# A change to a kernel

A Trainium2 kernel in raw Bass. Each change is traced through the code before it is run; then its result is given, and at the end why.

## The inputs

From the reference program:

~~~python
D_MODEL = 2048
BATCH = 1
SEQ = 512
DEPTH = 2
CHUNK = 64
HEAD_DIM = 64
D_MIX = D_MODEL
A_HEADS = (D_MIX // 2) // HEAD_DIM
A_WIDTH = A_HEADS * HEAD_DIM
A_LEFT_CHUNKS = 8
A_BAND = (A_LEFT_CHUNKS + 1) * CHUNK
MAX_REL_DIST = 128
B_HEADS = (D_MIX - A_WIDTH) // HEAD_DIM
B_WIDTH = B_HEADS * HEAD_DIM
B_KV_HEADS = max(1, B_HEADS // 8)
B_KV_WIDTH = B_KV_HEADS * HEAD_DIM
B_WINDOW = 128
B_BAND_CHUNKS = max(1, B_WINDOW // CHUNK)
B_BAND = B_BAND_CHUNKS * CHUNK
ROPE_THETA = 10000.0
EPS = 1e-6
NEG = -1e30
COL_SIZES = [A_WIDTH, A_WIDTH, A_WIDTH, A_WIDTH, B_WIDTH, B_KV_WIDTH, B_KV_WIDTH, B_WIDTH]
D_IN = sum(COL_SIZES)
SPLITS = [int(v) for v in np.cumsum(COL_SIZES)[:-1]]
kernel_name = "hybrid_chunked_relbias_swa_sink_gated"
_drawn_inputs = setup_inputs
def setup_inputs(seed: int = 0) -> dict:
    key = jax.random.key(seed)
    ks = jax.random.split(key, 8)
    x = jax.random.normal(ks[0], (BATCH, SEQ, D_MODEL), jnp.float32)
    norm_g = 1.0 + 0.02 * jax.random.normal(ks[1], (DEPTH, D_MODEL), jnp.float32)
    w_in = jax.random.normal(ks[2], (DEPTH, D_MODEL, D_IN), jnp.float32) * (D_MODEL ** -0.5)
    a_rel_bias = 0.1 * jax.random.normal(ks[3], (DEPTH, A_HEADS, 2 * MAX_REL_DIST + 1), jnp.float32)
    b_sinks = 0.5 * jax.random.normal(ks[4], (DEPTH, B_HEADS), jnp.float32)
    w_out = jax.random.normal(ks[5], (DEPTH, D_MIX, D_MODEL), jnp.float32) * (D_MIX ** -0.5)
    final_norm_g = 1.0 + 0.02 * jax.random.normal(ks[6], (D_MODEL,), jnp.float32)
    return {"x": x, "norm_g": norm_g, "w_in": w_in, "a_rel_bias": a_rel_bias,
            "b_sinks": b_sinks, "w_out": w_out, "final_norm_g": final_norm_g}
def setup_inputs(seed=0):
    import zlib
    import numpy as np
    out = dict(_drawn_inputs(seed))
    spreads = {}
    factors = {'norm_g': 8.0, 'a_rel_bias': 8.0, 'b_sinks': 8.0, 'final_norm_g': 2.79}
    for name, (base, spread) in spreads.items():
        noise = np.random.default_rng([zlib.crc32(name.encode()), seed]).standard_normal(out[name].shape)
        drawn = base * np.exp(spread * noise) if base else spread * noise
        out[name] = __import__('jax').numpy.asarray(drawn.astype(out[name].dtype))
    for name, factor in factors.items():
        out[name] = (out[name] * factor).astype(out[name].dtype)
    return out
~~~

## The kernel

This version passes the check below. Parts that the changes do not touch are left out, as marked.

~~~python
from contextlib import ExitStack
import numpy as np
import concourse.bass as bass
from concourse import mybir
F32 = mybir.dt.float32
F32R = mybir.dt.float32r
ALU = mybir.AluOpType
ACT = mybir.ActivationFunctionType
P = 128
SEQ = 512
D_MODEL = 2048
DEPTH = 2
# ... lines 13 to 23 left out
KT = D_MODEL // P
QT = SEQ // P
PAIRS = A_WIDTH // P
PTS = 4
# ... lines 28 to 37 left out
V_LAYER = PAIRS + 1
# ... lines 39 to 43 left out
SUM_K = 5
# ... lines 45 to 48 left out
SUM_PLACES = 3
SUM_TURNS = tuple(len(range(p, SUM_K, SUM_PLACES)) for p in range(SUM_PLACES))
PLAIN_FIRST = (SUM_PLACES * BLOCKS, SUM_PLACES * BLOCKS + PLAIN, SUM_PLACES * BLOCKS - PLAIN)
# ... lines 52 to 61 stand in the diff
IN_TURNS = (1, 2, 2, 2, 1)
HI_AHEAD = 3
LO_AHEAD = 2
# ... lines 65 to 93 left out
def trunk(nc, xT, w, rb, sinks, gains, cos, sin, eye, flip, ext, xs, ys, out):
    with ExitStack() as ctx:
# ... lines 96 to 99 left out
        def sem(name):
            return ctx.enter_context(nc.semaphore(name))
        with nc.sbuf_tensor("strips_tables", [P, 4, SEQ], F32) as strips_tables:
            strips = strips_tables[:, 0:2, :]
            cos_sb, sin_sb = strips_tables[:, 2, :], strips_tables[:, 3, :]
        y_sum_last = sb("y_sum_last", [P, 2, 2, SEQ], F32R)
        act_hi = sb("act_hi", [P, KT, SEQ], F32R)
        act_lo = sb("act_lo", [P, KT, SEQ], F32R)
        with nc.sbuf_tensor("xy", [P, KT, SEQ], F32) as xy:
            pass
        h_sum_t = sb("h_sum_t", [P, KT, SEQ], F32R)
# ... lines 111 to 115 left out
        v_st = sb("v_st", [P, 2048], F32R)
        probs = sb("probs", [P, 2, SEQ])
        with nc.sbuf_tensor("temp", [P, 7, SEQ], F32) as temp:
            pass
        temp_r = sb("temp_r", [P, 7, SEQ], F32R)
# ... lines 121 to 143 left out
        a_v = v_st[:, 0:1024].rearrange("p (t c) -> p t c", t=QT)
        v_own = v_st[:, 0:1024].rearrange("p (g t c) -> p g t c", g=2, t=QT)
        v_shift = v_st[:, 1024:2048].rearrange("p (g t c) -> p g t c", g=2, t=QT)
# ... lines 147 to 150 left out
        pt_b = [arena[:, Q_B + part * 2 * SEQ:Q_B + (part + 1) * 2 * SEQ].rearrange("p (b c) -> p b c", b=2)
                for part in range(2)]
        k_hi2, k_lo2 = k_st[:, 0, :, :], k_st[:, 1, :, :]
        ps_proj = [bank("ps_proj0"), bank("ps_proj1")]
        ps_s2 = ctx.enter_context(nc.psum_tensor("ps_s", [P, 2, SEQ], F32))
        ps_s = [ps_s2[:, 0, :], ps_s2[:, 1, :]]
        ps_t = [bank("ps_t0"), bank("ps_t1")]
        ps_o = [bank("ps_o0"), bank("ps_o1")]
# ... lines 159 to 169 left out
        presum = sem("presum")
        in_raw = [sem(f"in_raw{i}") for i in range(len(IN_FIRST))]
        in_done = sem("in_done")
        in_wsum = sem("in_wsum")
        in_copied = sem("in_copied")
        in_summed = sem("in_summed")
# ... lines 176 to 182 stand in the diff
        y_back = sem("y_back")
        first_done = sem("first_done")
# ... lines 185 to 257 left out
        def pair_a(L, a):
            return L * (2 * PAIRS) + a
# ... lines 260 to 281 left out
        def att_a(L, a):
            return pair_a(L, a), L * V_LAYER + a, step_a(L, a)
# ... lines 284 to 329 left out
        def y_sum(part, j):
# ... lines 331 to 334 left out
            first = (2048 if i == 3 else 0) + (part * 2 + r) * SEQ
            return buf[:, first:first + SEQ]
        def sum_banks(o):
            return (ps_proj, ps_t) if o % 2 else (ps_o, ps_s)
        def left_right(b):
            return b[:, 0:SEQ // 2], b[:, SEQ // 2:SEQ]
# ... lines 341 to 359 left out
        def in_passed(eng, L, u, j):
# ... lines 361 to 363 left out
            else:
                eng.wait_ge(in_done, L * (IN_PAIRS * 7 + PTS - 1) + (u * 14 + (half * 7 + i + PTS - 14)))
        def in_banks(pair):
            x, y = (ps_proj[0], ps_proj[1]), (ps_s[1], ps_t[1])
# ... lines 368 to 385 stand in the diff
        def carry_wait(eng):
            eng.sem_inc(carried, 1)
        @block.sync
        def _(sp):
# ... lines 390 to 416 left out
            def exchange(l, o):
                for s in range(2):
# ... lines 419 to 421 left out
                    if l < LAST:
                        sp.dma_start(xs[(j - 2) * P:(j - 1) * P, :], xy[:, j - 2, :]).then_inc(x_stored, 16)
# ... lines 424 to 431 left out
            def load_out(l):
# ... lines 433 to 450 left out
                if l < LAST:
                    for j in (OUT_TILES - 2, OUT_TILES - 1):
                        sp.wait_ge(x_ready, (l + 1) * KT + j + 1)
                        sp.dma_start(xs[j * P:(j + 1) * P, :], xy[:, j, :]).then_inc(x_stored, 16)
# ... lines 455 to 466 left out
            def keep_y(L, a):
                sp.wait_ge(y_done, pair_a(L, a) + 1)
                carry_wait(sp)
                sp.dma_start(ys[bass.ds(a * P, P), :], xy[:, Y_STAGE, :]).then_inc(y_kept, 16)
            def load_chunk(n, c):
                sp.dma_start(w_raw[:, n % 2, chunk(c)], w[n][:, chunk(c)]).then_inc(w_first[n][c], 16)
            def load_x(c):
                k, n = X_FIRST[c], X_TILES[c]
                sp.dma_start(xy[:, k:k + n, :], xT[:, k:k + n, :]).then_inc(x_in[c], 16)
# ... lines 476 to 494 left out
            with sp.Fori(0, DEPTH) as L:
# ... lines 496 to 528 left out
                sp.dma_start(xy[:, 0:PAIRS - 2, :], ys.rearrange("(t p) c -> p t c", p=P)).then_inc(y_back, 16)
# ... lines 530 to 560 left out
        def _(pe):
# ... lines 562 to 567 left out
            def project(T, s, pt, ready=None, ps=None, count=None, split=None):
                ps = ps_proj[s % 2] if ps is None else ps
                for k in range(pt * KC, (pt + 1) * KC):
                    if k % KC == 0:
                        if split is None:
                            pe.wait_ge(w_lo_done, T * PTS + (s * PTS + k // KC + 1))
                        else:
                            pe.wait_ge(w_lo_second, split)
                    if ready is not None:
                        ready(k)
                    last = k == KT - 1
                    mm = product(ps[:, :], s, k, k == 0, last)
                    if last:
                        mm.then_inc(proj_done, 1)
                if count is not None:
                    mm.then_inc(count, 1)
# ... lines 584 to 627 left out
            def scores_b(L, n):
# ... lines 629 to 631 left out
                if n == 0:
                    pe.wait_ge(k_done, L * V_LAYER + V_LAYER)
# ... lines 634 to 649 left out
            def values_b(L, n):
                kv = n // E_B // 2
                if n == 0:
                    pe.wait_ge(v_done, L * V_LAYER + V_LAYER)
# ... lines 654 to 656 left out
                for j, c, keys in blocks(n):
                    v = v_own if c % 2 or c == 0 else v_shift
                    for part in range(2):
                        mm = pe.matmul(ps_o[n % 2][:, j * 256:(j + 1) * 256], v[:, kv, c // 2, :],
                                       pt_b[part][:, n % 2, j * 256:(j + 1) * 256], start=part == 0, stop=part == 1,
                                       skip_group_check=True)
                mm.then_inc(o_done, 1)
            def attend(att, p):
                g, v, e0 = att
                if p in PV_A:
                    values_a(g, v, e0, PV_A.index(p))
                if p in TURN_A:
                    turn_a(e0, TURN_A.index(p))
                if p in SCORES_A:
                    scores_a(g, v, e0, SCORES_A.index(p))
# ... lines 672 to 678 left out
            def unit(T, att):
                for s in range(4):
                    if s > 1:
                        wait_bank(T, s)
                    for pt in range(PTS):
# ... lines 684 to 687 left out
                        project(T, s, pt)
            def sum_products_in(L, pair, i, n):
                (c1, c2), (pa, pb) = in_banks(pair)
                (c11, c12), (c21, _) = left_right(c1), left_right(c2)
                (p1, p6), (p5, p7) = left_right(pa), left_right(pb)
                h_hi = [left_right(act_hi[:, 2 * n + r, :]) for r in range(2)]
# ... lines 694 to 700 stand in the diff
                            (p7, S3, t_hi[0][1], t_lo[0][1]))
                for dst, b, hi, lo in products:
                    first = n == 0 and b in (W11, S1)
                    last = n == IN_SUM_K - 1 and dst not in (c11, c12, c21)
# ... lines 705 to 708 left out
                mm.then_inc(in_done, 1)
            def plain_products_in(pair, i, j):
                (c1, c2), _ = in_banks(pair)
                first = in_place(i).start
                for r, dst in enumerate((c1[:, :], c2[:, :])):
                    for k in range(2):
                        row = 2 * IN_SUM_K + 2 * j + k
                        cols = slice(first + (2 * r + k) * P, first + (2 * r + k + 1) * P)
                        last = j == KT // 2 - IN_SUM_K - 1 and k == 1
# ... lines 718 to 722 left out
                else:
                    mm.then_inc(in_done, 1)
            def unit_sums(T, L, u, att):
                for p in range(16):
                    attend(att, p)
                    if p == TURN_V_AT:
                        turn_v(T)
                    i = p % 8
                    kind, n = IN_CHUNKS[i]
                    q = pair_in(L, u, p)
                    if i == 0:
                        pe.wait_ge(in_summed, q * 4 + 4)
                    if i == 1:
                        pe.wait_ge(rows_added, q * 2 + (2 * L + 2))
                    pe.wait_ge(w_lo_done, T * PTS + (p + 1))
                    if kind == "s":
                        sum_products_in(L, p // 8, i, n)
                    else:
                        plain_products_in(p // 8, i, n)
# ... lines 742 to 751 left out
            def mean_square(L):
                pe.wait_ge(presum, L * 2 + 2)
# ... lines 754 to 757 left out
            def mean_square_half(h):
                sources = ((acc[1], presum, LAST * 2 + 3), (sq[0], half_sq, h * 2 + 1), (sq[1], half_sq, h * 2 + 2))
                for n, (src, ready, count) in enumerate(sources):
                    pe.wait_ge(ready, count)
# ... lines 762 to 840 left out
            for _ in range(WARM):
                pe.matmul(ps_t[0][:, 0:P], rstd[:, 0:P], rstd[:, 0:P], start=True, stop=True)
            for L in range(DEPTH):
                T = tile0(L)
                for pt in range(PTS):
                    project(T, 0, pt, ps=ps_t[0], ready=lambda k: pe.wait_ge(h_lo_done, L * KT + (k + 1)),
# ... lines 847 to 859 stand in the diff
                unit(T + A_SLOTS, att_a(L, PAIRS - 1))
                phase_b(L, T)
# ... lines 862 to 864 left out
                for pt in range(PTS):
                    for s in range(2):
# ... lines 867 to 869 left out
                        project(O, s, pt, ready=y_ready if s == 0 else None,
                                count=part_done if s == 0 and pt < PTS - 1 else None)
                for s in range(2):
                    pe.wait_ge(x_ready, L * KT + (KT + s + 1))
                    for pt in range(PTS):
                        project(O + 2, s, pt)
# ... lines 876 to 888 left out
        def _(act):
            def copy(dst, src, scale=1.0):
                return nc.scalar.activation(dst, src, ACT.Copy, scale=scale)
            def split_w(T, s, c, freed=None):
                if c == 0:
                    act.wait_ge(w_in[s % 2], T * 8 + ((s - s % 2) * 8 + 16))
                if freed is not None and c < PTS - 1:
                    act.wait_ge(freed[0], freed[1] + (c + 1))
                elif c == 0 or freed is not None:
                    act.wait_ge(proj_done, T + s)
                copy(w_hi[:, s % 2, chunk(c)], w_raw[:, s % 2, chunk(c)]).then_inc(w_hi_done, 1)
            def hi_v_a(v):
                act.wait_ge(v_turned, v + 1)
                copy(v_st[:, 0:1024].rearrange("p (t r c) -> p t r c", t=QT, c=64)[:, :, 0::3, :],
                     ps_o[0][:, :].rearrange("p (t r c) -> p t r c", t=QT, c=64)).then_inc(v_hi_done, 1)
# ... lines 904 to 966 left out
            def half_out(g, h, tile):
                act.wait_ge(o_done, g * 2 + (h + 1))
                copy(xy[64 * h:64 * h + 64, tile, :], ps_o[0][64 - 64 * h:128 - 64 * h, :]).then_inc(o_half, 1)
# ... lines 970 to 977 left out
            def attend(att, p, tile, other=lambda: None):
                g, v, e0 = att
                if p - 1 in SCORES_A:
                    normalise_a(e0, SCORES_A.index(p - 1))
                if p in TURN_A:
                    hi_p(g, e0, TURN_A.index(p))
                if p not in TURN_A:
                    other()
                if p in SCORES_A:
                    exp_a(e0, SCORES_A.index(p))
                if p in TURN_A:
                    other()
                if p in HALF_OUT_AT:
                    half_out(g, HALF_OUT_AT.index(p), tile)
# ... lines 992 to 1005 left out
            def scale_h(L, first, last):
                if first == 0:
# ... lines 1008 to 1024 stand in the diff
                    act.wait_ge(y_summed, (L * SUM_K + n + 1) * 4)
                    for j in (2 * n, 2 * n + 1):
                        copy(y_sum(0, j), xy[:, j, :]).then_inc(y_sum_hi, 1)
# ... lines 1028 to 1064 left out
            def hi_in(T, L, u, j):
                i = j % 8
                kind, n = IN_CHUNKS[i]
                if kind == "s":
                    act.wait_ge(in_wsum, (pair_in(L, u, j) * IN_SUM_K + (n + 1)) * 4)
# ... lines 1070 to 1083 left out
            def unit_sums(T, L, u, att, g, first=False, last=False):
                for p in range(16):
                    def other():
                        if last and p + HI_AHEAD >= 16:
                            hi_next(tile0(L) + A_SLOTS, L, p + HI_AHEAD - 16)
                        else:
                            hi_in(T, L, u, p + HI_AHEAD)
                    if p == HALF_OUT_AT[0]:
                        act.wait_ge(h_sum_lo, (L + 1) * (2 * IN_SUM_K))
                        act.wait_ge(y_kept, L * (16 * (PAIRS - 2)) + u * 16)
                        carry_wait(act)
                    attend(att, p, Y_STAGE, other)
                    if p == 1 and first:
                        hi_h_sums(L, IN_SUM_K - 1)
                    if p == TANH_AT:
                        gate(T - 2, t_gate)
                    if p == TURN_V_AT:
                        hi_v_a(att[1])
                    if p % 8 == SUM_AT:
                        copy_p1(L, u, p)
                    if p == HI_Q_AT:
                        hi_q(lambda: act.wait_ge(proj_free, T + 1), g)
                    if p == HI_K_AT:
                        hi_k(lambda: act.wait_ge(proj_free, T + 2))
            def unit(T, L, att, nxt):
                hi_next(T, L, PTS - 1)
                for s in range(4):
                    for pt in range(PTS):
                        p = s * PTS + pt
                        attend(att, p, PAIRS - 1, lambda: split_w(T, s + 1, pt))
                        if p == TANH_AT:
                            gate(T - 2, t_gate)
                        if p == TURN_V_AT:
                            hi_v_a(att[1])
                        duties(T, L, p, nxt)
# ... lines 1119 to 1125 stand in the diff
                    if p == 11:
                        hi_k(lambda: act.wait_ge(rope_done, L * ROPES + 1))
                    if p == 12:
                        hi_q_b(L, 0, t_q)
            def phase_b(L, T, points, split):
                for point in points:
# ... lines 1132 to 1134 left out
                    if point == 1:
                        hi_v_b(L * V_LAYER + PAIRS)
                    if point in Q_AT:
                        for i in range(2):
                            hi_q_b(L, Q_AT.index(point) * 2 + 2 + i, t_queries(i))
# ... lines 1140 to 1152 left out
            def squares_first(js):
                for j in js:
                    if j >= 4:
                        act.wait_ge(acc_done[j % 2], j // 2 - 1)
                    nc.scalar.activation(sq_first(j), xy[:, j, :], ACT.Square).then_inc(sq_done, 1)
# ... lines 1158 to 1163 left out
            for L in range(DEPTH):
                T = tile0(L)
                load_table(1)
                for c in range(PTS):
# ... lines 1168 to 1173 left out
                    for k in range(c * KC, (c + 1) * KC):
                        if L < 1:
                            if k in X_FIRST:
                                act.wait_ge(x_in[X_FIRST.index(k)], 16)
                                act.sem_inc(x_ready, X_TILES[X_FIRST.index(k)])
                        act.wait_ge(x_ready, L * KT + (k + 1))
                        nc.scalar.activation(act_hi[:, k, :], xy[:, k, :], ACT.Copy,
# ... lines 1181 to 1187 left out
                    if L < 1:
                        squares_first((c * KC + 1, c * KC + 3))
                act.wait_ge(w_hi_second, L * PTS + PTS)
                act.sem_inc(w_hi_done, PTS)
# ... lines 1192 to 1199 stand in the diff
                        split_first(2, c, 32)
# ... lines 1201 to 1207 stand in the diff
                        if p == 2 * PTS + 2:
# ... lines 1209 to 1222 stand in the diff
                unit(T + A_SLOTS, L, att_a(L, PAIRS - 1), ("b", None))
                O = T + IN_TILES
                rows = (rows_done, L * ROWS_LAYER + (PTS - 1))
                parts = (part_done, L * (PTS - 1))
                def hi_y(k):
# ... lines 1228 to 1235 left out
                    copy(act_hi[:, k, :], xy[:, k, :]).then_inc(y_hi_done, 1)
# ... lines 1237 to 1239 left out
                def weights(point):
                    split_w(T + (A_SLOTS + 4), point // PTS + 1, point % PTS)
# ... lines 1242 to 1245 left out
                    if point == 55:
                        split_w(O, 1, 0, rows)
                phase_b(L, T, range(POINTS_B), weights)
                def last_weights(point):
                    if point == 56:
                        hi_ys(4, 8)
                    if 57 <= point < 60:
                        split_w(O, 1, point - 56, rows)
# ... lines 1254 to 1281 left out
            for h in range(2):
                for s in range(2):
# ... lines 1284 to 1286 left out
                    nc.scalar.activation(sq[s][:, tokens(h)], xy[:, LAST_PAIR + s, tokens(h)], ACT.Square).then_inc(half_sq, 1)
# ... lines 1288 to 1297 left out
        def _(dve):
# ... lines 1299 to 1303 left out
            def split_w(T, s, c):
                dve.wait_ge(w_hi_done, T * PTS + (s * PTS + c + 1))
                low(w_lo[:, s % 2, chunk(c)], w_raw[:, s % 2, chunk(c)],
                    w_hi[:, s % 2, chunk(c)].bitcast(F32)).then_inc(w_lo_done, 1)
# ... lines 1308 to 1381 left out
            def normalise_b(L, n):
# ... lines 1383 to 1388 left out
                for j0, nj, keys in runs(n):
# ... lines 1390 to 1393 left out
                    last = nc.vector.tensor_tensor(rows, rows, inverse, ALU.mult)
# ... lines 1395 to 1409 left out
            def sum_halves_b(L, n):
                dve.wait_ge(o_half, out_b(L, n) + 1)
                D, e = divmod(n, E_B)
                for h in range(2):
                    rows = slice(64 * h, 64 * h + 64)
                    y = xy[rows, PAIRS + 2 * D:PAIRS + 2 * D + 2, e * P:(e + 1) * P].rearrange("p r (j c) -> p r j c", j=2)
                    last = nc.vector.tensor_tensor(y, out_cols(n, rows, h), t_halves(n, rows), ALU.add)
                last.then_inc(o_sum, 1)
            def sum_halves(g, h, tile):
                dve.wait_ge(o_half, g * 2 + (h + 1))
                rows = slice(64 * h, 64 * h + 64)
                nc.vector.tensor_tensor(xy[rows, tile, :], ps_o[0][rows, :], xy[rows, tile, :], ALU.add).then_inc(o_sum, 1)
# ... lines 1422 to 1442 left out
            def attend(att, p, L, ab, tile, other=lambda: None):
                g, v, e0 = att
                if p in SCORES_A:
                    bias_a(v, L * PAIRS + ab, e0, SCORES_A.index(p))
                other()
                if p in TURN_A:
                    lo_p(e0, TURN_A.index(p))
                if p in SCORES_A:
                    invert(e0, SCORES_A.index(p))
                if p in SUM_HALVES_AT:
                    h = SUM_HALVES_AT.index(p)
# ... lines 1454 to 1463 left out
                for n in at_point(point, 0):
                    bias_b(L, n)
# ... lines 1466 to 1476 stand in the diff
                        take(T, 2, t_graw, 0.5, ps=ps_o[0])
                if kind == "b":
# ... lines 1479 to 1482 left out
                    if p == 12:
                        lo_k(L * V_LAYER + PAIRS)
                    if p == 12:
                        dve.wait_ge(k_done, L * V_LAYER + V_LAYER)
# ... lines 1487 to 1496 left out
            def sum_of_products_in(L, u, p):
                q = pair_in(L, u, p)
                done = q * 4 + 4
                (p1, p6), (p5, p7) = (left_right(b) for b in in_banks(p // 8)[1])
                (w1l, w1r), (w2l, w2r) = left_right(in_w1), left_right(in_w2)
                dve.wait_ge(in_copied, q + 1)
                nc.vector.tensor_tensor(w2r, p6, w1l, ALU.add).then_inc(in_summed, 1)
                dve.wait_ge(in_summed, done + 1)
                nc.vector.tensor_tensor(w2l, p7, w2r, ALU.add).then_inc(in_summed, 1)
                nc.vector.tensor_tensor(w1r, p5, w2r, ALU.add).then_inc(in_summed, 1)
                dve.wait_ge(in_summed, done + 3)
# ... lines 1508 to 1523 left out
            def unit_sums(T, L, u, att, ab, g, v, first=False, last=False):
                for p in range(16):
                    def other():
                        if last and p + LO_AHEAD >= 16:
                            lo_next(tile0(L) + A_SLOTS, p + LO_AHEAD - 16)
                        else:
                            lo_in(T, p + LO_AHEAD)
                    if p == 0 and not first:
                        take_pair(T - 4, L, u - 1, 1, GATES_VALUES)
                    if p == 8:
                        take_pair(T, L, u, 0, QUERIES_KEYS)
                    attend(att, p, L, ab, Y_STAGE, other)
                    if p == 0 and not first:
                        scale_pair(L, u - 1, 1, GATES_VALUES)
                    if p == 8:
                        scale_pair(L, u, 0, QUERIES_KEYS)
                    if p < 2 and first:
                        lo_h_sums(L, p + 3)
                    if p == TURN_V_AT:
                        lo_v_a(att[1])
                    if p == GATE_AT:
                        gate(att[0])
                    if p % 8 == SUM_AT:
                        sum_of_products_in(L, u, p)
                    if p == LO_Q_AT:
# ... lines 1549 to 1572 stand in the diff
                    lo_next(T, c)
                for s in range(4):
                    for pt in range(PTS):
                        p = s * PTS + pt
                        def other():
                            if p == 0:
                                lo_next(T, PTS - 1)
                            else:
                                split_w(T, (p - 1) // PTS + 1, (p - 1) % PTS)
# ... lines 1582 to 1591 left out
                split_w(T, 4, PTS - 1)
# ... lines 1593 to 1626 left out
            def sum_y(L, n):
                dve.wait_ge(y_lo_done, L * KT + (2 * n + 2))
                y11, y12 = left_right(xy[:, 2 * n, :])
                y21, y22 = left_right(xy[:, 2 * n + 1, :])
                done = (L * SUM_K + n) * 4
                nc.vector.tensor_tensor(y11, y12, y11, ALU.subtract).then_inc(y_summed, 1)
                dve.wait_ge(y_summed, done + 1)
                nc.vector.tensor_tensor(y12, y22, y12, ALU.subtract).then_inc(y_summed, 1)
                dve.wait_ge(y_summed, done + 2)
                nc.vector.tensor_tensor(y22, y22, y11, ALU.subtract).then_inc(y_summed, 1)
                dve.wait_ge(y_summed, done + 3)
                nc.vector.tensor_tensor(y21, y21, y22, ALU.subtract).then_inc(y_summed, 1)
            def lo_y_sums(L, n):
                for j in (2 * n, 2 * n + 1):
                    dve.wait_ge(y_sum_hi, L * (2 * SUM_K) + (j + 1))
                    low(y_sum(1, j), xy[:, j, :], y_sum(0, j).bitcast(F32)).then_inc(y_sum_lo, 1)
            def sum_w(l, o, n):
                done = (nth(l, o) * SUM_K + n) * 4
# ... lines 1645 to 1647 left out
                dve.wait_ge(w_summed, done + 1)
                nc.vector.tensor_tensor(b[S2], b[S1], b[W11], ALU.subtract).then_inc(w_summed, 1)
                nc.vector.tensor_tensor(b[S3], b[W11], b[S3], ALU.subtract).then_inc(w_summed, 1)
                dve.wait_ge(w_summed, done + 3)
                nc.vector.tensor_tensor(b[S4], b[W12], b[S2], ALU.subtract).then_inc(w_summed, 1)
# ... lines 1653 to 1655 left out
            def sum_of_products(l, o):
                (p1, p6), (p5, p7) = (left_right(b) for b in sum_banks(o)[1])
                done = nth(l, o) * 6
                dve.wait_ge(p1_copied, nth(l, o) + 1)
                nc.vector.tensor_tensor(u_sum, p6, w1[:, 0:SEQ // 2], ALU.add).then_inc(p_summed, 1)
                dve.wait_ge(p_summed, done + 1)
                nc.vector.tensor_tensor(w2[:, 0:SEQ // 2], p7, u_sum, ALU.add).then_inc(p_summed, 1)
                nc.vector.tensor_tensor(w1[:, SEQ // 2:SEQ], p5, u_sum, ALU.add).then_inc(p_summed, 1)
                dve.wait_ge(p_summed, done + 2)
                nc.vector.tensor_tensor(w2[:, SEQ // 2:SEQ], p5, w2[:, 0:SEQ // 2], ALU.add).then_inc(p_summed, 1)
                for s, rows in enumerate((w1, w2)):
                    dve.wait_ge(p_summed, done + 3 + s)
                    dve.wait_ge(res_in[s], (l * (OUT_TILES // 2) + o + 1) * 16)
                    nc.vector.tensor_tensor(rows, rows, res[s], ALU.add).then_inc(p_summed, 1)
            def add_products(l, o):
                dve.wait_ge(proj_done, tile0(l) + IN_TILES + 2 * o + 3)
                for s, rows in enumerate((w1, w2)):
                    dve.wait_ge(p_summed, nth(l, o) * 6 + 5 + s)
                    nc.vector.tensor_tensor(xy[:, 2 * o + s, :], sum_banks(o)[0][s][:, :], rows, ALU.add).then_inc(x_ready, 1)
# ... lines 1675 to 1715 left out
            def presum_squares(L):
                dve.wait_ge(acc_done[0], L * (KT // 2) + KT // 2)
                dve.wait_ge(acc_done[1], L * (KT // 2 - 1) + (KT // 2 - 1))
                nc.vector.tensor_tensor(acc[1], acc[1], acc[0], ALU.add).then_inc(presum, 1)
                dve.wait_ge(sq_done, L * KT + KT)
                dve.wait_ge(presum, L * 2 + 1)
                nc.vector.tensor_tensor(acc[1], acc[1], sq[1], ALU.add).then_inc(presum, 1)
# ... lines 1723 to 1733 left out
            def sum_odd(L, j, half, src=sq[1], count=None):
                dve.wait_ge(sq_done, L * KT + (j + 1) if count is None else count)
# ... lines 1736 to 1752 left out
            for L in range(DEPTH):
                T = tile0(L)
                for c in range(PTS):
                    if L < 1:
                        split_w(0, 0, c)
                    for k in range(c * KC, (c + 1) * KC):
# ... lines 1759 to 1762 left out
                        low(act_lo[:, k, :], xy[:, k, :], act_hi[:, k, :].bitcast(F32),
# ... lines 1764 to 1776 left out
                for pt in range(PTS - 1):
                    split_w(T, 2, pt)
                if L < 1:
                    sums_even_first((0, 2))
                split_w(T, 2, PTS - 1)
                if L < 1:
                    sums_even_first(range(4, KT, 2))
                for s in (2, 3):
                    for pt in range(PTS):
                        p = s * PTS + pt
                        if p == 2 * PTS + 1:
# ... lines 1788 to 1810 stand in the diff
                if L > 0:
                    nc.vector.memset(strips[64:P, :, SEQ - CHUNK:SEQ], NEG).then_inc(strips_set, 1)
# ... lines 1813 to 1819 stand in the diff
                unit_sums(T + u * 4, L, u, att_a(L, u - 1), u - 1, pair_a(L, u), L * V_LAYER + u, last=True)
                unit(T + A_SLOTS, L, att_a(L, PAIRS - 1), PAIRS - 1, ("b", None, None))
                O = T + IN_TILES
                def lo_ys(first, last):
                    for k in range(first, last):
                        dve.wait_ge(y_hi_done, L * KT + (k + 1))
                        low(act_lo[:, k, :], xy[:, k, :], act_hi[:, k, :].bitcast(F32)).then_inc(y_lo_done, 1)
                def weights(point):
                    split_w(T + (A_SLOTS + 4), point // PTS + 1, point % PTS)
# ... lines 1829 to 1832 left out
                    if point == 55:
                        split_w(O, 1, 0)
                def last_weights(point):
                    if point == 56:
                        lo_ys(4, 8)
                    if 57 <= point < 60:
                        split_w(O, 1, point - 56)
# ... lines 1840 to 1842 left out
                    if 60 <= point < 63:
                        split_w(O, 2, point - 60)
# ... lines 1845 to 1850 left out
                split_w(O, 2, PTS - 1)
# ... lines 1852 to 1895 left out
            nc.vector.tensor_tensor(acc[1], acc[1], acc[0], ALU.add).then_inc(presum, 1)
# ... lines 1897 to 1908 left out
        def _(pool):
            def sum_even(L, j, half, src=sq[0], count=None):
                pool.wait_ge(sq_done, L * KT + (j + 1) if count is None else count)
# ... lines 1912 to 1917 left out
            def rope(n, src, L, i):
# ... lines 1919 to 1922 left out
                nc.gpsimd.tensor_tensor(t_cos, src, cos_sb[:, :], ALU.mult).then_inc(rope_cos, 1)
                pool.wait_ge(swapped, r * 64 + 64)
# ... lines 1925 to 1936 stand in the diff
                pool.wait_ge(h_summed, done + 2)
                nc.gpsimd.tensor_tensor(y22, y22, y11, ALU.subtract).then_inc(h_summed, 1)
                pool.wait_ge(h_summed, done + 3)
                nc.gpsimd.tensor_tensor(y21, y21, y22, ALU.subtract).then_inc(h_summed, 1)
            def sum_w_in(L, u, j):
                i = j % 8
                n = IN_CHUNKS[i][1]
                done = pair_in(L, u, j) * (4 * IN_SUM_K) + n * 4
# ... lines 1945 to 1947 left out
                pool.wait_ge(in_wsum, done + 1)
                nc.gpsimd.tensor_tensor(b[S2], b[S1], b[W11], ALU.subtract).then_inc(in_wsum, 1)
                nc.gpsimd.tensor_tensor(b[S3], b[W11], b[S3], ALU.subtract).then_inc(in_wsum, 1)
                pool.wait_ge(in_wsum, done + 3)
                nc.gpsimd.tensor_tensor(b[S4], b[W12], b[S2], ALU.subtract).then_inc(in_wsum, 1)
            pool.wait_ge(ext_made, 1)
# ... lines 1954 to 1961 stand in the diff
                            sum_w_in(L, u, j)
                B = tile0(L) + A_SLOTS
# ... lines 1964 to 2034 left out
~~~

## The check

Each version is built for the chip and then run in the instruction-level simulator with its race detector on. The run must end, and the outputs must be finite and agree with the reference within bounds. A version can fail by a data race, a semaphore race, a deadlock, NaN or inf, wrong values, a read of memory that it has not written, or a refusal by the build. The simulator fills memory that was never written with NaN and refuses most reads of bytes that still belong to an earlier tile.

## Change 1, to the kernel above

~~~diff
--- before.py
+++ after.py
@@ -52,10 +52,11 @@
 W11, W12, S3, W22, S1, S2, S4 = range(7)
 IN_SUM_K = 5
 IN_CHUNKS = (("p", 0), ("s", 0), ("s", 1), ("s", 2), ("s", 3), ("s", 4), ("p", 1), ("p", 2))
-H_ORDER = (4, 0, 1, 2, 3)
-H_SUMS_AT = (10, 11, 13, 14)
-H_SUMS_AFTER = {1: 1, 3: 2, 4: 4}
-SCALE_AT = {8: (0, 5), 9: (5, 7), 10: (7, 2 * IN_SUM_K)}
+H_HI_AT = ({8: 0, 10: 1, 11: 2, 13: 3}, {8: 0, 9: 1, 10: 2, 12: 3, 14: 4})
+H_LO_AT = ({9: 0, 14: 1}, {9: 0, 10: 1, 11: 2, 13: 3, 15: 4})
+SCALE_AT = ({8: (6, 8), 9: (8, 2 * IN_SUM_K)}, {})
+SQUARES_AT = (13, 8)
+SPREAD_AT = (18, 12)
 IN_PAIRS = 2 * (PAIRS - 1)
 IN_PLACE = (0, 1, 2, 3, 4, 1, 2, 3)
 IN_FIRST = (0, PLAIN, PLAIN + BLOCKS, PLAIN + 2 * BLOCKS, PLAIN + 3 * BLOCKS)
@@ -176,7 +177,6 @@
         rows_added = sem("rows_added")
         h_scaled = sem("h_scaled")
         h_summed = sem("h_summed")
-        last_summed = sem("last_summed")
         h_sum_hi = sem("h_sum_hi")
         h_sum_lo = sem("h_sum_lo")
         y_kept = sem("y_kept")
@@ -368,18 +368,13 @@
             return (y, x) if pair else (x, y)
         def h_sum(part, j):
             n, r = divmod(j, 2)
-            at = part * 2 + r
-            if n < 2:
-                return h_sum_t[:, 8 + 4 * n + at, :]
-            if n == 4:
-                return (y_sum_last[:, 1, r, :] if part == 0 else v_st[:, 1536:2048] if r else temp_r[:, 3, :])
-            if n == 3 and part:
-                return h_sum_t[:, 7, :] if r else v_st[:, 1024:1536]
-            if n == 2:
-                return h_sum_t[:, at, :]
-            return h_sum_t[:, 4 + r, :]
-        def h_tiles():
-            return [2 * n + r for n in H_ORDER for r in range(2)]
+            if part == 0 and n == 2:
+                return y_sum_last[:, 1, r, :]
+            if part == 0 and n == 3:
+                return v_st[:, 1024 + r * SEQ:1024 + (r + 1) * SEQ]
+            if part == 0 and n == 4:
+                return h_sum_t[:, 7, :] if r else temp_r[:, 3, :]
+            return h_sum_t[:, ((10, 14), (12, 0, 2, 4, 8))[part][n] + r, :]
         in_w1, in_w2 = t_sw, t_cos
         def score_bank(e):
             return ps_o[1] if e % 2 else ps_s[0]
@@ -694,7 +689,7 @@
                 h_lo = [left_right(act_lo[:, 2 * n + r, :]) for r in range(2)]
                 t_hi = [left_right(h_sum(0, 2 * n + r)) for r in range(2)]
                 t_lo = [left_right(h_sum(1, 2 * n + r)) for r in range(2)]
-                pe.wait_ge(h_sum_lo, (L * IN_SUM_K + H_ORDER.index(n) + 1) * 2)
+                pe.wait_ge(h_sum_lo, (L * IN_SUM_K + n + 1) * 2)
                 products = ((c11, W12, h_hi[1][0], h_lo[1][0]), (c12, S4, h_hi[1][1], h_lo[1][1]),
                             (c21, W22, t_hi[1][0], t_lo[1][0]), (p1, W11, h_hi[0][0], h_lo[0][0]),
                             (p5, S1, t_hi[0][0], t_lo[0][0]), (p6, S2, t_hi[1][1], t_lo[1][1]),
@@ -847,13 +842,15 @@
                             count=first_done if pt < PTS - 1 else None)
                     project(T, 1, pt, ps=ps_o[1], split=L * PTS + (pt + 1))
                 for s in (2, 3):
-                    for pt in range(PTS):
-                        project(T, s, pt, ps=ps_o[0] if s == 2 else ps_t[1], count=in_done if s == 3 and pt < PTS - 1 else None)
-                        if s == 2 and pt == PTS - 2:
+                    def root_between(k):
+                        if (s - 2) * KT + k == SQUARES_AT[L]:
                             mean_square(L)
                             pe.wait_ge(const_in, 16 * N_CONST)
-                        if s == 2 and pt == PTS - 1:
+                        if (s - 2) * KT + k == SPREAD_AT[L]:
                             spread(L)
+                    for pt in range(PTS):
+                        project(T, s, pt, ready=root_between, ps=ps_o[0] if s == 2 else ps_t[1],
+                                count=in_done if s == 3 and pt < PTS - 1 else None)
                 with pe.Fori(1, PAIRS) as u:
                     unit_sums(T + u * 4, L, u, att_a(L, u - 1))
                 pe.wait_ge(in_summed, (L + 1) * (IN_PAIRS * 4) + 4)
@@ -1008,17 +1005,14 @@
                     act.wait_ge(h_lo_done, L * KT + KT)
                     if L > 0:
                         act.wait_ge(x_stored, 16 * OUT_TILES)
-                for k in h_tiles()[first:last]:
+                for k in range(first, last):
                     nc.scalar.activation(xy[:, k, :], xy[:, k, :], ACT.Copy,
                                          scale=gain_sb[:, L * KT + k:L * KT + k + 1]).then_inc(h_scaled, 1)
-            def hi_h_sums(L, m):
-                if m == 0:
-                    act.wait_ge(last_summed, (L + 1) * 4)
-                else:
-                    act.wait_ge(h_summed, (L * (IN_SUM_K - 1) + m) * 4)
-                if m in H_SUMS_AFTER:
-                    act.wait_ge(h_sum_lo, (L * IN_SUM_K + H_SUMS_AFTER[m]) * 2)
-                for j in h_tiles()[2 * m:2 * m + 2]:
+            def hi_h_sums(L, n):
+                act.wait_ge(h_summed, (L * IN_SUM_K + n + 1) * 4)
+                if n == IN_SUM_K - 1:
+                    act.wait_ge(h_sum_lo, (L * IN_SUM_K + n) * 2)
+                for j in (2 * n, 2 * n + 1):
                     copy(h_sum(0, j), xy[:, j, :]).then_inc(h_sum_hi, 1)
             def hi_y_sums(L, first, last):
                 for n in range(first, last):
@@ -1119,7 +1113,7 @@
             def duties(T, L, p, nxt):
                 kind, g = nxt
                 if kind == "a_first":
-                    if p == 12:
+                    if p == 11:
                         hi_q(lambda: act.wait_ge(proj_free, T + 1), g)
                         hi_k(lambda: act.wait_ge(proj_free, T + 2))
                 if kind == "b":
@@ -1192,8 +1186,11 @@
                 if L > 0:
                     square(L, KT - 2, KT // 2 - 1, 0)
                     square(L, KT - 1, KT // 2 - 1, 1)
-                    for pt in range(PTS):
+                    scale_h(L, 0, 5)
+                    for pt in range(PTS - 1):
                         split_w(T, 2, pt, (first_done, L * (PTS - 1)))
+                    scale_h(L, 5, 2 * IN_SUM_K)
+                    split_w(T, 2, PTS - 1, (first_done, L * (PTS - 1)))
                 if L < 1:
                     for c in range(PTS - 1):
                         act.wait_ge(first_done, c + 1)
@@ -1201,7 +1198,11 @@
                     squares_first((0, 2))
                     act.wait_ge(proj_done, 2)
                     split_first(2, PTS - 1, 32)
-                    squares_first(range(4, KT, 2))
+                    scale_h(L, 0, 2)
+                    for j in range(4, KT, 2):
+                        squares_first((j,))
+                        if j < 12:
+                            scale_h(L, j // 2, j // 2 + 1)
                 for s in (2, 3):
                     for pt in range(PTS):
                         p = s * PTS + pt
@@ -1209,14 +1210,14 @@
                             root(L)
                         if s == 2:
                             split_w(T, 3, pt)
-                        if p in SCALE_AT:
-                            scale_h(L, *SCALE_AT[p])
-                        if p in H_SUMS_AT:
-                            hi_h_sums(L, H_SUMS_AT.index(p))
+                        if p in SCALE_AT[L]:
+                            scale_h(L, *SCALE_AT[L][p])
+                        if p in H_HI_AT[L]:
+                            hi_h_sums(L, H_HI_AT[L][p])
                         if s == 3 and pt > 0:
                             hi_in(T, L, 1, pt - 1)
                         duties(T, L, p, ("a_first", pair_a(L, 0)))
-                unit_sums(T + 4, L, 1, att_a(L, 0), pair_a(L, 1), first=True)
+                unit_sums(T + 4, L, 1, att_a(L, 0), pair_a(L, 1), first=L < 1)
                 with act.Fori(2, PAIRS - 1) as u:
                     unit_sums(T + u * 4, L, u, att_a(L, u - 1), pair_a(L, u))
                 unit_sums(T + (PAIRS - 1) * 4, L, PAIRS - 1, att_a(L, PAIRS - 2), pair_a(L, PAIRS - 1), last=True)
@@ -1466,11 +1467,11 @@
             def duties(T, L, p, nxt):
                 kind, g, v = nxt
                 if kind == "a_first":
-                    if p == 12:
+                    if p == 11:
                         dve.wait_ge(ext_out, 16)
                         take(T, 0, t_q, ps=ps_t[0])
                         take(T, 1, t_k, ps=ps_o[1])
-                    if p == 13:
+                    if p == 12:
                         lo_q(g)
                         lo_k(v)
                     if p == 14:
@@ -1549,24 +1550,11 @@
                         lo_q(g)
                     if p == LO_K_AT:
                         lo_k(v)
-            def sum_last_h(L):
-                n = H_ORDER[0]
-                dve.wait_ge(h_scaled, L * (2 * IN_SUM_K) + 2)
-                y11, y12 = left_right(xy[:, 2 * n, :])
-                y21, y22 = left_right(xy[:, 2 * n + 1, :])
-                nc.vector.tensor_tensor(y11, y12, y11, ALU.subtract).then_inc(last_summed, 1)
-                dve.wait_ge(last_summed, L * 4 + 1)
-                nc.vector.tensor_tensor(y12, y22, y12, ALU.subtract).then_inc(last_summed, 1)
-                dve.wait_ge(last_summed, L * 4 + 2)
-                nc.vector.tensor_tensor(y22, y22, y11, ALU.subtract).then_inc(last_summed, 1)
-                dve.wait_ge(last_summed, L * 4 + 3)
-                nc.vector.tensor_tensor(y21, y21, y22, ALU.subtract).then_inc(last_summed, 1)
-            def lo_h_sums(L, m):
-                if m == 0:
-                    dve.wait_ge(presum, L * 2 + 2)
-                for i in (2 * m, 2 * m + 1):
-                    j = h_tiles()[i]
-                    dve.wait_ge(h_sum_hi, L * (2 * IN_SUM_K) + (i + 1))
+            def lo_h_sums(L, n):
+                if n > 0:
+                    dve.wait_ge(h_sum_lo, (L * IN_SUM_K + n) * 2)
+                for j in (2 * n, 2 * n + 1):
+                    dve.wait_ge(h_sum_hi, L * (2 * IN_SUM_K) + (j + 1))
                     low(h_sum(1, j), xy[:, j, :], h_sum(0, j).bitcast(F32)).then_inc(h_sum_lo, 1)
             def unit(T, L, att, ab, nxt):
                 for c in range(LO_AHEAD, PTS - 1):
@@ -1788,23 +1776,21 @@
                             presum_squares(L)
                         if p == 2 * PTS + 2:
                             invert_root(L)
-                        if p == 3 * PTS:
+                        if p == 2 * PTS + 3:
                             take_rstd(L)
                         duties(T, L, p, ("a_first", pair_a(L, 0), L * V_LAYER))
                         if s == 2:
                             split_w(T, 3, pt)
                         elif pt > PTS - 1 - LO_AHEAD:
                             lo_in(T + 4, pt - (PTS - LO_AHEAD))
-                        if p == 9:
-                            sum_last_h(L)
-                        if p in H_SUMS_AT[:2]:
-                            lo_h_sums(L, H_SUMS_AT.index(p))
+                        if p in H_LO_AT[L]:
+                            lo_h_sums(L, H_LO_AT[L][p])
                 dve.wait_ge(k_done, L * V_LAYER + 1)
                 take(T, 3, t_v, ps=ps_t[1])
                 dve.wait_ge(proj_free, T + 4)
                 dve.sem_inc(rows_added, 2)
-                lo_h_sums(L, 2)
                 if L < 1:
+                    lo_h_sums(L, 2)
                     dve.wait_ge(const_in, 16 * N_CONST)
                     nc.vector.tensor_scalar(nsink[:, :], psink[:, :], -1.0, None, ALU.mult).then_inc(nsink_set, 1)
                     dve.wait_ge(nsink_set, 1)
@@ -1813,7 +1799,7 @@
                     dve.wait_ge(strips_set, 1)
                     dve.wait_ge(x_stored, 16 * OUT_TILES)
                     carry_wait(dve)
-                unit_sums(T + 4, L, 1, att_a(L, 0), 0, pair_a(L, 1), L * V_LAYER + 1, first=True)
+                unit_sums(T + 4, L, 1, att_a(L, 0), 0, pair_a(L, 1), L * V_LAYER + 1, first=L < 1)
                 with dve.Fori(2, PAIRS - 1) as u:
                     unit_sums(T + u * 4, L, u, att_a(L, u - 1), u - 1, pair_a(L, u), L * V_LAYER + u)
                 u = PAIRS - 1
@@ -1925,12 +1911,11 @@
                 nc.gpsimd.tensor_tensor(t_sw, t_sw, sin_sb[:, :], ALU.mult).then_inc(rope_cos, 1)
                 pool.wait_ge(rope_cos, r * 2 + 2)
                 nc.gpsimd.tensor_tensor(src, t_cos, t_sw, ALU.add).then_inc(rope_done, 1)
-            def sum_h(L, m):
-                n = H_ORDER[m]
-                pool.wait_ge(h_scaled, L * (2 * IN_SUM_K) + (2 * m + 2))
+            def sum_h(L, n):
+                pool.wait_ge(h_scaled, L * (2 * IN_SUM_K) + (2 * n + 2))
                 y11, y12 = left_right(xy[:, 2 * n, :])
                 y21, y22 = left_right(xy[:, 2 * n + 1, :])
-                done = L * (4 * IN_SUM_K - 4) + (m - 1) * 4
+                done = L * (4 * IN_SUM_K) + n * 4
                 nc.gpsimd.tensor_tensor(y11, y12, y11, ALU.subtract).then_inc(h_summed, 1)
                 pool.wait_ge(h_summed, done + 1)
                 nc.gpsimd.tensor_tensor(y12, y22, y12, ALU.subtract).then_inc(h_summed, 1)
@@ -1954,8 +1939,8 @@
             pool.dma_start(ext, ext_sb[:, :]).then_inc(ext_out, 16)
             pool.wait_ge(const_in, 16 * N_CONST)
             with pool.Fori(0, DEPTH) as L:
-                for m in range(1, IN_SUM_K):
-                    sum_h(L, m)
+                for n in range(IN_SUM_K):
+                    sum_h(L, n)
                 with pool.Fori(1, PAIRS) as u:
                     for j in range(16):
                         if IN_CHUNKS[j % 8][0] == "s":
~~~

### Trace

1. Hunks in order.
 - Constants: H_ORDER, H_SUMS_AT and H_SUMS_AFTER go; per-layer tables H_HI_AT, H_LO_AT, SCALE_AT, SQUARES_AT and SPREAD_AT come.
 - Semaphore `last_summed` is removed.
 - `h_sum`: new homes for 18 of the 20 tiles, in `h_sum_t`, `y_sum_last`, `v_st` and `temp_r`.
 - PE: `h_sum_lo` count by n; `mean_square` and `spread` move inside tiles 2 and 3 through `ready`.
 - ACT: scaling in order 0..9 and earlier, new `hi_h_sums`, `hi_q` at p=11, `first=L < 1`.
 - DVE: `sum_last_h` removed, new `lo_h_sums`, `take` at 11, `lo_q` at 12, `take_rstd` at 11.
 - Pool: `sum_h` for five n, counts of 20 per layer.

2. Homes. `xy` is released at once and `h_sum_t` has its exact size, so `h_sum_t[:, t]` appears to be `xy` tile t; likewise `temp_r` over `temp`. Part 0: n0 in 10,11; n1 in 14,15; n2 in `y_sum_last[:,1]`; n3 in `v_st` 1024..2047; n4 in `temp_r` 3 and tile 7. Part 1: n0 in 12,13; n1 in 0,1; n2 in 2,3; n3 in 4,5; n4 in 8,9. No home occurs twice. Tile 6 is the only unused one of 16, and the old map also left exactly tile 6 out. So the set held through the A units is unchanged. No allocation grows.

3. Does a part 1 write destroy a source still needed? `low(h_sum(1, 2), xy[:, 2, :], ...)` writes tile 0. Readers of tile 0 are hi n0, covered by `h_sum_hi` 3, and lo n0, covered by `dve.wait_ge(h_sum_lo, ... n * 2)` = 2. n2 writes 2,3 after count 4; n3 writes 4,5 after count 6. n4 writes 8 from 8 and 9 from 9, element by element. Hi n4 writes tile 7, a source of n3: `if n == IN_SUM_K - 1: act.wait_ge(h_sum_lo, ... n * 2)` waits for 8, which includes both n3 lows. Closed.

4. Are tiles 10 to 15 free when first overwritten? ACT waits `h_lo_done, L * KT + KT` on the `first == 0` call, so all DVE lows have read `xy`. Layer 1 also waits `x_stored, 16 * OUT_TILES`, covering the store DMAs. ACT's own square reads come earlier, and its waits on `acc_done` and `h_summed` and in root cover them before these writes. DVE writes 12,13 after `h_sum_hi` 1, incremented behind those same ACT reads.

5. Scaling against squares in layer 0. Odd tiles are squared inside the first loop (`c * KC + 1`, `c * KC + 3`, with KC 4 by KT over PTS). Then 0 and 2; `scale_h(L, 0, 2)` takes 0,1. j=4 squares 4 and scales 2; j=6 scales 3; j=8 scales 4, squared two trips earlier; j=10 scales 5; j=12 and 14 scale nothing. p=8 takes 6,7 and p=9 takes 8,9. No tile is scaled before its square. The total is 2+4+2+2 = 10. Layer 1: 5+5 = 10, after the squares of KT-2 and KT-1.

6. Pool counts. `h_scaled` wait is 10L + 2n+2; `done = L * 20 + n * 4`, so layer 0 ends at 20 and layer 1 starts at 20. ACT waits (5L+n+1)*4: 4, 8, ..., 20, then 24..40. Only Pool increments. The old `H_ORDER` and `last_summed` leave together; no printed wait still names either. The PE wait (5L+n+1)*2 matches in-order lows, 10 per layer, and `(L + 1) * (2 * IN_SUM_K)` before the stage write still means all of them.

7. Coverage of the schedules. Layer 0 hi: n 0..3 at p 8,10,11,13, n4 in `unit_sums` at p==1. Lo: n0 at 9, n1 at 14, n2 after the loop, n3 and n4 at p 0,1 (`p + 3`). Layer 1 hi: 8,9,10,12,14; lo: 9,10,11,13,15; `first=L < 1` drops the tail calls and the loose `lo_h_sums(L, 2)` is under `if L < 1`. Each n runs once, ascending.

8. The removed `presum` wait in lo m=0: it protected the old write to `temp_r` 3. Does a new write there come before the squares are consumed? Hi n3 is at p=13 or 12 and hi n4 later still. ACT calls `root(L)` in the same loop before them, in the block guarded by `if p == 2 * PTS + 2:`, and root needs PE's mean square, which waits `presum, L * 2 + 2`. `y_sum_last` is written at p=10 or 11, after root in program order. The body of root is left out, but its input can only be that result. The early writes at 8 and 9 touch only tiles 10..15.

9. Deadlock, layer 0. PE stops at tile 2, k=13 for `presum`. DVE gives it at p=9, after `split_w(T, 3, 0)`, which needs ACT p=8. ACT's wait there is `proj_done, T + 3`. Read as a plain completion count, that would mean tile 2 finished, which would block the passing version too, since it also put `mean_square` before the end of tile 2. The constant in `act.wait_ge(proj_done, 2)` after `first_done` for tile 0's chunks suits a count that is one ahead; the setup lines are left out. With that, tile 1 suffices and the cycle does not exist. Correction to any plain reading: the constant is offset by one.
 ACT p=8 then waits for Pool's 4, fed by scales already issued. Root at p=10 needs the mean square only. Spread is at tile 3, k=2, behind `w_lo_done` for tile 3 chunk 0, given by DVE at p=8. `take_rstd` at p=11 precedes `split_w(T, 3, 3)`, but PE needs only chunk 0 for k=2. No cycle.

10. Deadlock, layer 1. Mean square is at tile 2 k=8, spread at k=12. Tile 2's chunk 3 is split before the loop. ACT reaches root at p=10 after Pool's n0 and n1; DVE reaches p=10 after lo n0, fed by hi n0 at ACT p=8. Hi n4 at ACT p=14 waits 18, met by lo n3 at DVE p=13, fed by hi n3 at ACT p=12. DVE p=14 needs `hi_in` 0, issued at ACT p=13. Lo n4 at DVE p=15 follows. `x_stored` depends only on layer 0 stores. Closed as far as printed.

11. Tail in layer 0: ACT p==1 waits `h_sum_lo` 8, given by lo n3 at DVE p=0. DVE's `lo_in(T, 2)` there needs a hi chunk that ACT issues three ahead, before `unit_sums`. PE's s4 product at p=5 waits for 10. It drains.

12. Moved `take` and `hi_q`. At p=11 `take_rstd` comes before duties, so rstd is fresh. DVE's takes at 11 need no ACT result of p=11; ACT's `hi_q` waits `proj_free`, T+1 and T+2; `lo_q` follows at DVE p=12. `take(T, 2, ...)` stays at p=14 or later.

13. PSUM. Which bank does `spread` write? In layer 0 it now lands inside tile 3's accumulation in `ps_t[1]`. By the Trainium skill (PSUM page), a `first_mm` clears the bits of its whole bank and quadrants, so sharing would lose partial sums. The old position, with tiles 0, 1 and 2 not yet taken, rules out `ps_t[0]`, `ps_o[1]` and `ps_o[0]`, which also covers layer 1, where spread sits inside tile 2. `ps_t[1]` is not excluded by a printed line, since the bodies are left out; `ps_proj` and `ps_s` are idle then and harmless. This stays open, without evidence of a fault.

14. Later reuse. The `y_back` load fills tiles 0..5, whose last reader is n3 in both maps. Tile 7 is written by the last pair after PE's later `o_done`. Tiles 8 and 9 now hold n4 part 1, read until the last s4 product; B outputs write them after later PE work. `v_st` upper half is rewritten for phase B after the A units.

15. Weighing. Every printed count balances, each new home has its earlier readers ordered, and no wait cycle appears. The riskiest new access is ACT's write of n4's high part into tile 7, a source of n3, closed by `act.wait_ge(h_sum_lo, (L * IN_SUM_K + n) * 2)`. The residual risk is the hidden bank of `spread` and hidden users of `temp` 3. The forecast is a pass.

Verdict before the run: it passes the check (chance of passing: 82 in 100).

### Result

The version failed with a data race.

~~~text
PsumBankConflict: PSUM bank conflict (core 0): DVE READ(ps_s) and the earlier PE WRITE(ps_s) both use PSUM bank 3, partitions 0-31, and nothing orders them: the earlier instruction is PE instruction #4946 and engine DVE is only synchronized with PE instructions through #4921.
Prior Instruction I-4724 :  PE Matmult out=[dt.float32@ps_s_set+512:[[1024, 128], [1, 256]]] in=[dt.float32r@act_hi_set:[[8192, 128], [1, 256]], dt.float32r@w_hi_set+512:[[4096, 128], [1, 128]]] start_tensor_calc=True stop_tensor_calc=False tile_size=(128, 128) tile_position=(0, 0) 
Current Instruction I-12490 : DVE TensorTensor wait:S[in_summed]>=60 out=[dt.float32@temp_set+2560:[[3584, 128], [1, 512]]] in=[dt.float32@ps_s_set+512:[[1024, 128], [1, 512]], dt.float32@temp_set+1024:[[3584, 128], [1, 512]]] op=AluOpType.add  update:S[rows_added]++1
~~~

## Trying a fix

DVE reads `ps_s[1]` after `in_summed` 60 and increments `rows_added`. PE's earlier write there is #4946; DVE is synchronized only through #4921. `first=L < 1` makes `first` false in layer 1. DVE's `if p == 0 and not first` then calls `take_pair(T - 4, L, u - 1, 1, GATES_VALUES)` at `u` = 1. Pair 0 does not exist: its number is likely 13, layer 0's last, and 13 * 4 + 8 = 60. PE already writes `p1` of pair 14 into that bank. `scale_pair` repeats the slip, and `rows_added` gains spurious counts. Step 7 saw only the dropped tail calls. A repair must keep `first` true for every layer's first unit and limit only the tail lows to layer 0. ACT's `first` guards nothing except `hi_h_sums`, so it stays.

~~~diff
--- before.py
+++ after.py
@@ -1539,5 +1539,5 @@
                     if p == 8:
                         scale_pair(L, u, 0, QUERIES_KEYS)
-                    if p < 2 and first:
+                    if p < 2 and first and L < 1:
                         lo_h_sums(L, p + 3)
                     if p == TURN_V_AT:
@@ -1800,5 +1800,5 @@
                     dve.wait_ge(x_stored, 16 * OUT_TILES)
                     carry_wait(dve)
-                unit_sums(T + 4, L, 1, att_a(L, 0), 0, pair_a(L, 1), L * V_LAYER + 1, first=L < 1)
+                unit_sums(T + 4, L, 1, att_a(L, 0), 0, pair_a(L, 1), L * V_LAYER + 1, first=True)
                 with dve.Fori(2, PAIRS - 1) as u:
                     unit_sums(T + u * 4, L, u, att_a(L, u - 1), u - 1, pair_a(L, u), L * V_LAYER + u)
~~~

With `first=True`, both layers skip the take and scale of a pair before the first one, so `rows_added` grows only by real pairs and the tile-3 increment. The added `L < 1` keeps layer 1 at five lows, all before the unit, for ten `h_sum_lo` increments. `L` is a plain Python value here, so no register condition arises. What the race may have hidden is the rest of layer 1 and the final values; the new homes and counts balance, so a pass is likely. Chance of passing: 89 in 100.

The patched version passed the check.

The run confirms that restoring DVE's `first=True`, with the lows under `L < 1`, cures the race; the patched version was not run on a chip. No overlap is given up and the layer schedules stay. "Pair 0 does not exist" is wrong: unit 0 has no product pair (its tiles are projected plainly), while pair 0 of unit 1 is taken at p = 8. "A repair must keep `first` true" is too strong: guarding both `if p == 0 and not first:` blocks would serve. The pair number 13 rests on left-out lines, as "likely" says.

## Why change 1 failed

DVE and PE accesses to one PSUM bank and partitions need an order. Before the change, `first=True` in both layers kept the spurious take away, so each take followed its own pair's products.

A chip could be harmed: the PSUM page of the Trainium skill reports a collision error and wrong data when a TensorE write and a VectorE read overlap in one bank and quadrant, and the take is spurious anyway.

The trace in hindsight. Step 7 went wrong. It looked at only one use of the flag, while DVE's `unit_sums` prints three: `if p < 2 and first:` and two of `if p == 0 and not first:`. Trying L = 1, u = 1, p = 0 gives `u - 1` = 0, while the loops start at unit 1. This was visible before the run.

Step 15's "Every printed count balances" is false. The kernel's `rows_added` totals (2 + 28 = 30 after layer 0, 32 before layer 1's unit 1) have no room for another take, so later `rows_added` waits could also pass early (not run). That semaphore was never counted in the trace.

Step 13 looked for PSUM trouble at `spread`; the run blames another place, and the patched version keeps that placement.

To carry over. When a change alters the value passed for a boolean parameter, list every use of it in each engine's function, the negated ones included, and run the first trip with the new value. Here that meant asking whether the pair of the previous unit that `not first` takes exists.
